# A change to a kernel

A Trainium2 kernel in Tile for eight cores. Each change is traced through the code before it is run; then its result is given, and at the end why.

## The inputs

From the reference program:

~~~python
D_MODEL = 1024
BATCH = 1
SEQ = 512
DEPTH = 1
SB_HEADS = 8
SB_HEAD_DIM = 64
SB_WIDTH = SB_HEADS * SB_HEAD_DIM
Q_BLOCK = 128
RW_HEADS = 8
RW_HEAD_DIM = 64
RW_WIDTH = RW_HEADS * RW_HEAD_DIM
DECAY_LORA = 64
ICLR_LORA = 64
GATE_LORA = 128
GN_EPS = 64e-5
D_FF = 4 * D_MODEL
PLE_DIM = 256
NORM_EPS = 1e-6
SB_COLS = 3 * SB_WIDTH
RW_COLS = 3 * RW_WIDTH + DECAY_LORA + ICLR_LORA + GATE_LORA
GATE_COLS = 2 * D_MODEL
IN_COLS = SB_COLS + RW_COLS + GATE_COLS
kernel_name = "hybrid_stickbreak_rwkv7_gated_block"
_drawn_inputs = setup_float32
def setup_float32(seed: int = 0) -> dict:
    key = jax.random.key(0)
    ks = jax.random.split(key, 26)
    nrm = lambda k, shape, fan_in: jax.random.normal(k, shape, jnp.float32) * (fan_in ** -0.5)
    gain = lambda k, shape: 1.0 + 0.02 * jax.random.normal(k, shape, jnp.float32)
    L = DEPTH
    return {
        "x": jax.random.normal(ks[0], (BATCH, SEQ, D_MODEL), jnp.float32),
        "p": jax.random.normal(ks[1], (DEPTH, BATCH, SEQ, PLE_DIM), jnp.float32),
        "attn_norm_g": gain(ks[2], (L, D_MODEL)),
        "w_in": nrm(ks[3], (L, D_MODEL, IN_COLS), D_MODEL),
        "shift_mu": jax.random.uniform(ks[4], (L, RW_COLS), jnp.float32, 0.0, 1.0),
        "decay_w0": jax.random.uniform(ks[5], (L, RW_WIDTH), jnp.float32, -3.0, 1.0),
        "decay_w2": 0.5 * nrm(ks[6], (L, DECAY_LORA, RW_WIDTH), DECAY_LORA),
        "iclr_a0": 0.1 * jax.random.normal(ks[7], (L, RW_WIDTH), jnp.float32),
        "iclr_a2": 0.5 * nrm(ks[8], (L, ICLR_LORA, RW_WIDTH), ICLR_LORA),
        "gate_g2": nrm(ks[9], (L, GATE_LORA, RW_WIDTH), GATE_LORA),
        "k_k": 0.85 + 0.02 * jax.random.normal(ks[10], (L, RW_WIDTH), jnp.float32),
        "k_a": gain(ks[11], (L, RW_WIDTH)),
        "r_k": 0.1 * jax.random.normal(ks[12], (L, RW_HEADS, RW_HEAD_DIM), jnp.float32),
        "ln_x_w": gain(ks[13], (L, RW_WIDTH)),
        "ln_x_b": 0.01 * jax.random.normal(ks[14], (L, RW_WIDTH), jnp.float32),
        "w_up_sb": nrm(ks[15], (L, SB_WIDTH, D_MODEL), SB_WIDTH),
        "w_up_rw": nrm(ks[16], (L, RW_WIDTH, D_MODEL), RW_WIDTH),
        "w_out": nrm(ks[17], (L, D_MODEL, D_MODEL), D_MODEL),
        "mlp_norm_g": gain(ks[18], (L, D_MODEL)),
        "w_ff1": nrm(ks[19], (L, D_MODEL, D_FF), D_MODEL),
        "w_ff2": nrm(ks[20], (L, D_FF, D_MODEL), D_FF),
        "ple_norm_g": gain(ks[21], (L, D_MODEL)),
        "w_ple_gate": nrm(ks[22], (L, D_MODEL, D_MODEL), D_MODEL),
        "w_ple_proj": nrm(ks[23], (L, PLE_DIM, D_MODEL), PLE_DIM),
        "final_norm_g": gain(ks[24], (D_MODEL,)),
    }
def setup_float32(seed=0):
    import zlib
    import numpy as np
    out = dict(_drawn_inputs(seed))
    spreads = {}
    factors = {'attn_norm_g': 4.111,
     'decay_w2': 4.08,
     'iclr_a0': 4.384,
     'k_k': 200.0,
     'k_a': 8.0,
     'ln_x_w': 200.0,
     'ln_x_b': 200.0,
     'mlp_norm_g': 23.814,
     'ple_norm_g': 200.0,
     'final_norm_g': 23.02,
     'p': 16.207,
     'w_ple_gate': 34.358,
     'w_ple_proj': 16.116}
    for name, (base, spread) in spreads.items():
        noise = np.random.default_rng([zlib.crc32(name.encode()), seed]).standard_normal(out[name].shape)
        drawn = base * np.exp(spread * noise) if base else spread * noise
        out[name] = __import__('jax').numpy.asarray(drawn.astype(out[name].dtype))
    for name, factor in factors.items():
        out[name] = (out[name] * factor).astype(out[name].dtype)
    return out
def setup_inputs():
    return {k: jnp.asarray(v).astype(jnp.bfloat16) for k, v in setup_float32(0).items()}
~~~

## The kernel

This version passes the check below. Parts that the changes do not touch are left out, as marked.

~~~python
import math
from contextlib import ExitStack
import numpy as np
import concourse.bass as bass
from concourse import mybir
ALU = mybir.AluOpType
ACT = mybir.ActivationFunctionType
BF = mybir.dt.bfloat16
F16 = mybir.dt.float16
F32 = mybir.dt.float32
F32R = mybir.dt.float32r
ALL = [list(range(8))]
CORES = ("core_a", "core_b", "hbm")
DC = math.exp(-0.5)
# ... lines 15 to 30 left out
def _tables():
# ... lines 32 to 35 left out
    cols["ident"] = (r == c).astype(np.float32)
    cols["up_strict"] = ((r < c) & same).astype(np.float32)
    cols["up_incl"] = ((r <= c) & same).astype(np.float32)
    cols["lo_strict"] = ((r > c) & same).astype(np.float32)
    cols["negtri"] = -(r >= c).astype(np.float32)
    cols["causal"] = (r < c).astype(np.float32)
    cols["negmask"] = -60000.0 * (r >= c).astype(np.float32)
    cols["bdones"] = same.astype(np.float32)
    cols["center"] = (r == c).astype(np.float32) - same / 64.0
    cols["mean"] = same / 64.0
    cols["lo1"] = (((r // 2) == (c // 2)) & (r > c)).astype(np.float32)
    for s in (1, 2, 4, 8, 16, 32):
        cols["up%d" % s] = (((r // (2 * s)) == (c // (2 * s))) & ((r // s) < (c // s))).astype(np.float32)
    cols["id64"] = 64.0 * (r == c)
    names = list(cols)
    return names, np.concatenate([cols[n] for n in names], axis=1).astype(np.float16)
def kernel(tc, ins, outs):
    nc = tc.nc
    out = outs[0]
    V, S, G, T = nc.vector, nc.scalar, nc.gpsimd, nc.tensor
    pid = nc.sync.partition_id()
    def mm(o, l, r, start=True, stop=True, **kw):
        return T.matmul(o, lhsT=l, rhs=r, start=start, stop=stop, **kw)
    with (
        tc.sbuf_pool(name="c", bufs=1) as cp,
        tc.sbuf_pool(name="w", bufs=1) as wp,
# ... lines 62 to 68 stand in the diff
        def bank(shape, nm):
            return ps.tile(shape, F32, name=nm, tag="bank")
        def abank(shape, nm):
            return pa_.tile(shape, F32, name=nm, tag="abank")
        NAT = "natural_log_exp_and_others"
        SIG = "sigmoid_and_others"
        S.preload_act_table_set(NAT)
        gains = cp.tile([128, 4, 8], BF, name="gains")
        mul_ = cp.tile([128, 2], BF, name="mul_")
        vec = cp.tile([64, 16], BF, name="vec")
        mu = ins["shift_mu"][0]
        ident = cp.tile([128, 128], F16, name="ident")
        G.memset(ident[:], 1.0)
        G.affine_select(out=ident[:], in_=ident[:], pattern=[[1, 128]], compare_op=ALU.is_equal,
                        fill=0.0, base=0, channel_multiplier=-1)
        xt = [dp.tile([128, 1024], BF, name=f"xt{i}", tag=f"xt{i}") for i in range(4)]
        for i in range(4):
            nc.sync.dma_start(out=xt[i][:], in_=ins["x"][0, 128 * i:128 * i + 128, :])
        S.dma_start(out=gains[:, 0, :], in_=ins["attn_norm_g"][0].rearrange("(p k) -> p k", k=8))
        S.dma_start(out=mul_[:], in_=mu[1536:1792].rearrange("(a p) -> p a", p=128))
        for j, o in enumerate((512, 0, 1024)):
            nc.sync.dma_start(out=vec[:, j:j + 1], in_=mu[bass.ds(pid * 64 + o, 64)].unsqueeze(1))
        w2a2 = cp.tile([128, 64], BF, name="w2a2")
        S.dma_start(out=w2a2[0:64, :], in_=ins["decay_w2"][0])
        S.dma_start(out=w2a2[64:128, :], in_=ins["iclr_a2"][0])
        for col, nm in ((3, "decay_w0"), (4, "iclr_a0"), (5, "k_k"), (6, "k_a")):
            G.dma_start(out=vec[:, col:col + 1], in_=ins[nm][0].unsqueeze(1))
        G.dma_start(out=vec[:, 8:9], in_=ins["r_k"][0, 0].unsqueeze(1))
        g2 = cp.tile([128, 64], BF, name="g2")
        G.dma_start(out=g2[:], in_=ins["gate_g2"][0])
        G.dma_start(out=vec[:, 9:10], in_=ins["ln_x_w"][0].unsqueeze(1))
        G.dma_start(out=vec[:, 10:11], in_=ins["ln_x_b"][0].unsqueeze(1))
        win = ins["w_in"][0].rearrange("(p kt) c -> p kt c", kt=8)
        wl = dp.tile([128, 8, 256], BF, name="wl")
        wk = dp.tile([128, 8, 64], BF, name="wk", tag="wk")
        wr = dp.tile([128, 8, 64], BF, name="wr", tag="wr")
        wv = dp.tile([128, 8, 64], BF, name="wv", tag="wv")
        wqk = dp.tile([128, 8, 128], BF, name="wqk")
        wav = dp.tile([128, 8, 64], BF, name="wav")
        wg = dp.tile([128, 8, 2, 128], BF, name="wg")
        nc.sync.dma_start(out=wl[:], in_=win[:, :, 3072:3328])
        nc.sync.dma_start(out=wk[:], in_=win[:, :, bass.ds(pid * 64 + 2048, 64)])
        nc.sync.dma_start(out=wr[:], in_=win[:, :, bass.ds(pid * 64 + 1536, 64)])
        nc.sync.dma_start(out=wv[:], in_=win[:, :, bass.ds(pid * 64 + 2560, 64)])
        names, tab = _tables()
        tab_d = nc.inline_tensor(tab, "consts_tab")
        tb = cp.tile([128, tab.shape[1]], F16, name="tb")
        nc.sync.dma_start(out=tb[:], in_=tab_d[:])
        M = {n: tb[:, 128 * i:128 * i + 128] for i, n in enumerate(names)}
        nc.sync.dma_start(out=wqk[:, :, 0:64], in_=win[:, :, bass.ds(pid * 64, 64)])
        nc.sync.dma_start(out=wqk[:, :, 64:128], in_=win[:, :, bass.ds(pid * 64 + 512, 64)])
        nc.sync.dma_start(out=wav[:], in_=win[:, :, bass.ds(pid * 64 + 1024, 64)])
        nc.sync.dma_start(out=wg[:, :, 0, :], in_=win[:, :, bass.ds(pid * 128 + 3328, 128)])
        nc.sync.dma_start(out=wg[:, :, 1, :], in_=win[:, :, bass.ds(pid * 128 + 4352, 128)])
        xo = lp.tile([64, 1024], BF, name="xo")
        nc.sync.dma_start(out=xo[:], in_=ins["x"][0, bass.ds(pid * 64, 64), :])
        po = lp.tile([64, 256], BF, name="po")
        nc.sync.dma_start(out=po[:], in_=ins["p"][0, 0])
        def wload(nm, src_ap, kt):
            t = wp.tile([128, kt, 1024 if kt != 8 or nm != "w_ff1" else 512], BF, name="t_" + nm)
            r = src_ap.rearrange("(kt p) c -> p kt c", p=128)
            for k in range(0, kt, 2):
# ... lines 131 to 133 left out
        for n, nm in enumerate(("mlp_norm_g", "ple_norm_g")):
            nc.sync.dma_start(out=gains[:, n + 1, :], in_=ins[nm][0].rearrange("(k p) -> p k", p=128))
        nc.sync.dma_start(out=gains[:, 3, :], in_=ins["final_norm_g"][:].rearrange("(k p) -> p k", p=128))
# ... lines 137 to 140 left out
        wpp = wload("w_ple_proj", ins["w_ple_proj"][0], 2)
        wpg = wload("w_ple_gate", ins["w_ple_gate"][0], 8)
        ones = cp.tile([128, 128], BF, name="ones")
        G.memset(ones[:], 1.0)
        nones = cp.tile([128, 128], F16, name="nones")
        G.memset(nones[:], -1.0)
        zeros = cp.tile([128, 128], F16, name="zeros")
        G.memset(zeros[:], 0.0)
        hT = [dp.tile([128, 8, 258], F16, name=f"hT{h}") for h in range(2)]
        G.memset(hT[0][:, :, 0:2], 0.0)
        epsb = cp.tile([128, 8], F32, name="epsb")
        for j, val in enumerate((64e-5 / 256, 1e-6, -math.log(8.0), 10.0 * math.log(2.0))):
            G.memset(epsb[:, j:j + 1], val)
        scm = cp.tile([128, 256], F32, name="scm")
        G.memset(scm[:], 1.0)
        G.memset(scm[:].rearrange("p (c t) -> p c t", t=64)[:, :, 0:1], 0.0)
        e1 = dp.tile([128, 4, 65], F32, name="e1")
        G.memset(e1[:, :, 0:1], 1.0)
# ... lines 159 to 282 stand in the diff
        V.scalar_tensor_tensor(bneg[:], kkn[:], -1.0, ic[:], op0=ALU.mult, op1=ALU.mult)
# ... lines 284 to 445 stand in the diff
                for j in range(4):
                    mm(ptm[:, g, j, :], src[hs, j, 128 * g:128 * g + 128], ident[hs, hs])
# ... lines 448 to 465 stand in the diff
            mm(pP[hs, g % 2], tt[:, g, 1, :], kbm[:, g, 1])
        dw = dp.tile([128, 4, 64], F32, name="dw")
        for h in range(2):
            hs = slice(64 * h, 64 * h + 64)
            G.tensor_tensor(dw[hs], ident[hs, hs].unsqueeze(1).broadcast_to([64, 4, 64]),
                            e1[hs, :, 64:65].broadcast_to([64, 4, 64]), op=ALU.mult)
        Pc = dp.tile([128, 4, 64], F16, name="Pc")
        V.tensor_tensor(Pc[:], pP[:].rearrange("p a b c -> p (a b) c"), dw[:], op=ALU.add)
        pQ = bank([128, 4, 64], "pQ")
        mm(pQ[:].rearrange("p a b -> p (a b)"), zeros[:], src[:, 0, :], skip_group_check=True)
        for c in range(7):
            n = c + 1
            hn = slice(64 * (n // 4), 64 * (n // 4) + 64)
            g, e = c // 2, c % 2
            mm(pQ[hn, n % 4, :], kbm[:, g, 0, e, :], rh[:, g, 2, :], start=False, skip_group_check=True)
            mm(pQ[hn, n % 4, :], kbm[:, g, 1, e, :], tt[:, g, 0, :], start=False, skip_group_check=True)
        pG = bank([128, 2, 128], "pG")
        for g in range(4):
            hs = slice(64 * (g // 2), 64 * (g // 2) + 64)
            mm(pG[hs, g % 2], tt[:, g, 1, :], ab[:, g, 1, :])
        Gc = dp.tile([128, 256], F16, name="Gc")
        V.tensor_tensor(Gc[:], pG[:].rearrange("p a b -> p (a b)"), ar[:, 1, :].bitcast(F32), op=ALU.add)
        pY = bank([128, 256], "pY")
        mm(pY[:], zeros[:], src[:, 0, :], skip_group_check=True)
        st = dp.tile([128, 4, 64], F16, name="st")
        for c in range(7):
            hc = slice(64 * (c // 4), 64 * (c // 4) + 64)
            n = c + 1
            hn = slice(64 * (n // 4), 64 * (n // 4) + 64)
            if c > 0:
                mm(pQ[hn, n % 4, :], Pc[hc, c % 4, :], st[hc, c % 4, :], start=False, skip_group_check=True)
            V.tensor_copy(st[hn, n % 4, :], pQ[hn, n % 4, :])
            ts = slice(64 * (n % 4), 64 * (n % 4) + 64)
            mm(pY[hn, ts], st[hn, n % 4, :], Gc[hn, ts], start=False, skip_group_check=True)
            if c < 4:
                g = c
                hs = slice(64 * (g // 2), 64 * (g // 2) + 64)
# ... lines 503 to 508 stand in the diff
        gg = dp.tile([128, 256], F32, name="gg", tag="wr")
        S.copy(gg[:], pg[:])
        pvb = bank([128, 4], "pvb")
        mm(pvb[:, 0:3], idup[:].rearrange("p a b -> p (a b)"), vec[:, 8:11])
# ... lines 513 to 530 stand in the diff
            o = lp.tile([128, 4, 64], F16, name=nm)
            r2 = recv[:].rearrange("p (k e) f -> p k e f", e=2)
            V.tensor_copy(o[0:64], r2[:, :, 0, :])
            S.copy(o[64:128], r2[:, :, 1, :])
            pu = bank([128, 8, 64], nm + "p")
            for ct in range(8):
                for kt in range(4):
                    mm(pu[:, ct, :], wt[:, kt, 128 * ct:128 * ct + 128], o[:, kt, :], start=kt == 0, stop=kt == 3)
            return pu
        ys = dp.tile([128, 256], F16, name="ys")
        V.tensor_copy(ys[:], pY[:])
        pc = bank([128, 256], "pc")
        mm(pc[:], M["center"], ys[:])
        sq = dp.tile([128, 256], BF, name="sq")
        S.square(sq[:], pc[:])
        pvv = bank([128, 256], "pvv")
        mm(pvv[:], M["mean"], sq[:])
        lv = dp.tile([128, 256], F32, name="lv", tag="kk2")
        S.activation(lv[:], pvv[:], ACT.Ln, bias=epsb[:, 0:1])
        rv = dp.tile([128, 256], F32, name="rv", tag="n2")
        S.activation(rv[:], lv[:], ACT.Exp, scale=-0.5)
        rg = dp.tile([128, 256], F32, name="rg", tag="rn")
        V.tensor_tensor(rg[:], rv[:], wgn[:], op=ALU.mult)
        o1 = dp.tile([128, 256], F32, name="o1", tag="sw")
        V.tensor_tensor(o1[:], pc[:], rg[:], op=ALU.mult)
        ow = dp.tile([64, 8, 64], F16, name="ow", tag="kkn")
        for h in range(2):
            hs = slice(64 * h, 64 * h + 64)
            V.tensor_tensor(ow[:, 4 * h:4 * h + 4, :], c4(o1[hs, :]), c4(bvg[hs, :]), op=ALU.add)
        owr = lp.tile([64, 8, 64], F16, name="owr")
        a2a(owr[:], ow[:], "R p S f -> S p R f")
        S.preload_act_table_set(SIG)
        gs = lp.tile([128, 2, 8, 64], F16, name="gs", tag="yr1")
        S.activation(gs[:], gr[:], ACT.Sigmoid)
        S.preload_act_table_set(NAT)
        pus = up(oar, wus, "osT")
        msb = lp.tile([128, 8, 64], F32, name="msb")
# ... lines 568 to 570 left out
        dp = tok.enter_context(tc.sbuf_pool(name="e", bufs=1, reuse_waits="tile"))
# ... lines 572 to 575 left out
        V.tensor_tensor(mg[:], mrw[:], msb[:], op=ALU.add)
        def proj(wt, rhs, nm):
            o = bank([128, 8, 64], nm)
            for ct in range(8):
                for kt in range(8):
                    mm(o[:, ct, :], wt[:, kt, 128 * ct:128 * ct + 128], rhs[:, kt, :], start=kt == 0, stop=kt == 7)
# ... lines 582 to 584 left out
        V.tensor_tensor(x1[:], px1[:], xoT[:], op=ALU.add)
        def norm(x, gi, nm, bias):
            sq = dp.tile([128, 8, 64], BF, name=nm + "q")
            S.square(sq[:], x[:])
            xg_ = dp.tile([128, 8, 64], F32, name=nm + "g")
            V.tensor_tensor(xg_[:], x[:], gf[:, gi, :].unsqueeze(2).broadcast_to([128, 8, 64]), op=ALU.mult)
            pss = bank([128, 64], nm + "p")
            for kt in range(8):
                mm(pss[:], ones[:], sq[:, kt, :], start=kt == 0, stop=kt == 7)
            l = dp.tile([128, 64], F32, name=nm + "l")
            S.activation(l[:], pss[:], ACT.Ln, scale=1.0 / 1024, bias=epsb[:, 1:2])
            r = dp.tile([128, 64], F32, name=nm + "r")
            if bias is None:
                S.activation(r[:], l[:], ACT.Exp, scale=-0.5)
            else:
                S.activation(r[:], l[:], ACT.Exp, scale=-0.5, bias=bias)
            h = dp.tile([128, 8, 64], F16, name=nm + "h")
            V.tensor_tensor(h[:], xg_[:], r[:].unsqueeze(1).broadcast_to([128, 8, 64]), op=ALU.mult)
            return h
        h2 = norm(x1, 1, "n2", epsb[:, 2:3])
        ha = lp.tile([128, 8, 8, 64], F16, name="ha", tag="big")
# ... lines 606 to 616 left out
        with tc.collective(replica_groups=ALL, shared_outs=[t[:] for t in yr], sems=4) as cc:
            def arrive(q):
                cc.wait_inc(cc.sems[q], inc, acquire=[yr[q][:]])
            for q in range(4):
                yq = dp.tile([128, 2, 512], F16, name=f"yq{q}")
                for c in range(2):
                    ct = 2 * q + c
# ... lines 624 to 630 left out
                inc = cc.remote_dma_broadcast_einops(yr[q][:], yq[:].rearrange("p c (s f) -> p c s f", s=8),
                                                     remote_sem=cc.sems[q], rearrange="R p c S f -> S p R c f")
# ... lines 633 to 657 left out
        for kt in range(8):
# ... lines 659 to 664 left out
        for a in range(2):
# ... lines 666 to 668 left out
            hs = slice(64 * a, 64 * a + 64)
# ... lines 670 to 679 left out
~~~

## The check

Each version is built for the chip and then run in the instruction-level simulator with its race detector on. The run must end, and the outputs must be finite and agree with the reference within bounds. A version can fail by a data race, a semaphore race, a deadlock, NaN or inf, wrong values, a read of memory that it has not written, or a refusal by the build. The simulator fills memory that was never written with NaN and refuses most reads of bytes that still belong to an earlier tile. Tile gives a tile its slot at its first write; tiles of one tag take their slots in the order in which the code first writes them, while other ready work may be reordered; a deadlock over slots is found when the kernel is built. The race detector takes semaphore waits and drains, with what follows from them, as order. Queue order serves between TensorE's matmuls and transposes, except in the row-tile case below; on another engine it does not order a compute instruction's write after an earlier compute instruction's read, whatever the distance. It also counts as data races, when nothing orders them, two engines on one PSUM bank and 32-partition quadrant, reads included; two matmuls from different row tiles of one tiling mode into one bank and quadrant; and two Pool instructions in which different Q7 cores both read or both write the same 16 partitions, the cores being counted from each operand's start partition. A wait on an engine's compute instruction covers its earlier compute instructions. Most reads of SBUF or PSUM bytes last written under another tensor's name are refused, padding included.

## Change 1, to the kernel above

~~~diff
--- before.py
+++ after.py
@@ -62,7 +62,7 @@
         tc.sbuf_pool(name="l", bufs=1) as lp,
         tc.psum_pool(name="ps", bufs=5) as ps,
         tc.psum_pool(name="pa", bufs=3) as pa_,
-        tc.manual_schedule(engines={mybir.EngineType.Activation}),
+        tc.manual_schedule(engines={mybir.EngineType.Activation, mybir.EngineType.DVE, mybir.EngineType.PE}),
     ):
         head = ExitStack()
         dp = head.enter_context(tc.sbuf_pool(name="d", bufs=1))
@@ -159,124 +159,154 @@
         kbm = dp.tile([128, 4, 2, 2, 64], F16, name="kbm")
         G.memset(kbm[:], 0.0)
         gf = cp.tile([128, 4, 8], F32, name="gf")
-        V.tensor_copy(gf[:, 0, :], gains[:, 0, :])
         muf = cp.tile([128, 2], F32, name="muf")
-        V.tensor_copy(muf[:], mul_[:])
         omu = cp.tile([128, 2], F32, name="omu")
-        V.tensor_scalar(omu[:], mul_[:], -1.0, 1.0, op0=ALU.mult, op1=ALU.add)
         idup = cp.tile([64, 2, 64], F16, name="idup")
-        V.tensor_copy(idup[:], ident[0:64, 0:64].unsqueeze(1).broadcast_to([64, 2, 64]))
         idr = cp.tile([128, 128], F32R, name="idr")
-        V.tensor_copy(idr[:], ident[:])
+        bdr = cp.tile([128, 128], F32R, name="bdr")
         ss = dp.tile([128, 4], F32, name="ss")
         rs = dp.tile([128, 4], F32, name="rs")
-        for i in range(4):
-            junk = dp.tile([128, 1024], BF, name="junk", tag="junk", bufs=1)
-            if i % 2 == 0:
-                S.activation(junk[:], xt[i][:], ACT.Square, accum_out=ss[:, i:i + 1])
-            else:
-                junk2 = dp.tile([128, 1024], BF, name="junk2", tag="junk2", bufs=1)
-                V.scalar_tensor_tensor(junk2[:], xt[i][:], 1.0, xt[i][:], op0=ALU.mult, op1=ALU.mult,
-                                       accum_out=ss[:, i:i + 1])
-            if i % 2 == 0:
-                continue
-            q = slice(i - 1, i + 1)
+        junk = [dp.tile([128, 1024], BF, name=f"junk{n}", tag=f"junk{n}") for n in range(2)]
+        dg = [dp.tile([128, 128], F16, name=f"dg{t}") for t in range(4)]
+        def sq_act(i):
+            S.activation(junk[0][:], xt[i][:], ACT.Square, accum_out=ss[:, i:i + 1])
+        def sq_dve(i):
+            V.scalar_tensor_tensor(junk[1][:], xt[i][:], 1.0, xt[i][:], op0=ALU.mult, op1=ALU.mult,
+                                   accum_out=ss[:, i:i + 1])
+        def rstd(q):
             S.activation(rs[:, q], ss[:, q], ACT.Ln, scale=1.0 / 1024, bias=epsb[:, 1:2])
             S.activation(rs[:, q], rs[:, q], ACT.Exp, scale=-0.5)
-            for t in (i - 1, i):
-                dg = dp.tile([128, 128], F16, name="dg", tag="dg", bufs=4)
-                V.tensor_scalar(dg[:], ident[:], rs[:, t:t + 1], None, op0=ALU.mult)
-                xv = xt[t][:].rearrange("p (c k) -> p k c", k=8)
-                for a in range(2):
-                    pt = abank([128, 4, 128], "pt")
-                    for k in range(4):
-                        mm(pt[:, k, :], xv[:, 4 * a + k, :], dg[:])
-                    h, o = t // 2, 128 * (t % 2) + 2
-                    dst = hT[h][:, 4 * a:4 * a + 4, o:o + 128]
-                    if a == 1 and t != 1:
-                        for k in range(4):
-                            S.mul(dst[:, k], pt[:, k, :], gf[:, 0, 4 + k:5 + k])
-                    else:
-                        V.tensor_tensor(dst, pt[:], gf[:, 0, 4 * a:4 * a + 4].unsqueeze(2).broadcast_to([128, 4, 128]),
-                                        op=ALU.mult)
-            if i == 1:
-                V.tensor_copy(hT[1][:, :, 0:2], hT[0][:, :, 256:258])
+        def diag(t):
+            V.tensor_scalar(dg[t][:], ident[:], rs[:, t:t + 1], None, op0=ALU.mult)
+        def transpose(t, a, on_act):
+            xv = xt[t][:].rearrange("p (c k) -> p k c", k=8)
+            pt = (abank if a else bank)([128, 4, 128], "pt")
+            for k in range(4):
+                mm(pt[:, k, :], xv[:, 4 * a + k, :], dg[t][:])
+            h, o = t // 2, 128 * (t % 2) + 2
+            dst = hT[h][:, 4 * a:4 * a + 4, o:o + 128]
+            if on_act:
+                for k in range(4):
+                    S.mul(dst[:, k], pt[:, k, :], gf[:, 0, 4 * a + k:4 * a + k + 1])
+            else:
+                V.tensor_tensor(dst, pt[:], gf[:, 0, 4 * a:4 * a + 4].unsqueeze(2).broadcast_to([128, 4, 128]),
+                                op=ALU.mult)
+        sq_act(0)
+        sq_dve(1)
+        V.tensor_copy(gf[:, 0, :], gains[:, 0, :])
+        rstd(slice(0, 2))
+        sq_act(2)
+        diag(0)
+        diag(1)
+        sq_act(3)
+        rstd(slice(2, 4))
+        transpose(0, 0, False)
+        transpose(0, 1, False)
+        transpose(1, 0, False)
+        transpose(1, 1, False)
+        V.tensor_copy(hT[1][:, :, 0:2], hT[0][:, :, 256:258])
+        diag(2)
+        diag(3)
+        transpose(2, 0, False)
+        transpose(2, 1, True)
+        transpose(3, 0, False)
+        transpose(3, 1, True)
         S.preload_act_table_set(SIG)
+        V.tensor_copy(muf[:], mul_[:])
+        V.tensor_scalar(omu[:], mul_[:], -1.0, 1.0, op0=ALU.mult, op1=ALU.add)
+        V.tensor_copy(idup[:], ident[0:64, 0:64].unsqueeze(1).broadcast_to([64, 2, 64]))
         vf = cp.tile([128, 16], F32, name="vf")
         om = cp.tile([128, 8], F32, name="om")
+        def shifter(col, src_, osrc, nm):
+            m = dp.tile([128, 2, 128], F32R, name=nm)
+            G.tensor_scalar(m[:, 0], ident[:], src_[:, col:col + 1], None, op0=ALU.mult)
+            G.tensor_scalar(m[:, 1], ident[:], osrc[:, col:col + 1], None, op0=ALU.mult)
+            return m
+        def lora_mm(c0, nm, mk):
+            u = mk([128, 512], nm)
+            for h in range(2):
+                for kt in range(8):
+                    mm(u[:, 256 * h:256 * h + 256], wl[:, kt, c0:c0 + 128], hT[h][:, kt, 2:258],
+                       start=kt == 0, stop=kt == 7)
+            raw = dp.tile([128, 514], F32R, name=nm + "r", tag="lorat", bufs=2)
+            S.copy(raw[:, 2:514], u[:])
+            return raw
+        def lora_shift(raw, m, nm, mk):
+            o = mk([128, 512], nm)
+            G.memset(raw[:, 0:2].bitcast(F32), 0.0)
+            mm(o[:], m[:, 1], raw[:, 2:514], start=True, stop=False)
+            mm(o[:], m[:, 0], raw[:, 1:513], start=False, stop=True)
+            return o
+        def half_mm(wt, nm, mk):
+            u = mk([128, 257], nm)
+            for h in range(2):
+                for kt in range(8):
+                    mm(u[64 * h:64 * h + 64, :], wt[:, kt, :], hT[h][:, kt, 1:258],
+                       start=kt == 0, stop=kt == 7)
+            raw = dp.tile([128, 258], F32R, name=nm + "r", tag="halfr", bufs=3)
+            S.copy(raw[:, 1:258], u[:])
+            return raw
+        def half_shift(raw, m, nm, mk):
+            o = mk([128, 256], nm)
+            mm(o[:], m[:, 1], raw[:, 2:258], start=True, stop=False)
+            mm(o[:], m[:, 0], raw[:, 1:257], start=False, stop=True)
+            return o
+        def c4(t):
+            return t.rearrange("p (c t) -> p c t", t=64)
+        shl = [shifter(n, muf, omu, f"shl{n}") for n in range(2)]
+        raw_wa = lora_mm(0, "xwa", bank)
         pvf = bank([128, 16], "pvf")
         mm(pvf[:, 0:7], idup[:].rearrange("p a b -> p (a b)"), vec[:, 0:7])
         V.tensor_copy(vf[:, 0:7], pvf[:, 0:7])
         V.tensor_scalar(om[:, 0:7], vf[:, 0:7], -1.0, 1.0, op0=ALU.mult, op1=ALU.add)
-        def lora_mm(c0, nm):
-            u = bank([128, 512], nm)
-            for h in range(2):
-                for kt in range(8):
-                    mm(u[:, 256 * h:256 * h + 256], wl[:, kt, c0:c0 + 128], hT[h][:, kt, 2:258],
-                       start=kt == 0, stop=kt == 7)
-            return u
-        def lora_shift(u, col, nm):
-            tmp = dp.tile([128, 513], F32, name=nm + "t", tag="lorat", bufs=1)
-            G.memset(tmp[:, 0:1], 0.0)
-            S.mul(tmp[:, 1:513], u[:], muf[:, col:col + 1])
-            us = dp.tile([128, 512], F32, name=nm + "s", tag="loras", bufs=1)
-            V.scalar_tensor_tensor(us[:], u[:], omu[:, col:col + 1], tmp[:, 0:512], op0=ALU.mult, op1=ALU.add)
-            return us
-        def half_mm(wt, nm):
-            u = bank([128, 257], nm)
-            for h in range(2):
-                for kt in range(8):
-                    mm(u[64 * h:64 * h + 64, :], wt[:, kt, :], hT[h][:, kt, 1:258],
-                       start=kt == 0, stop=kt == 7)
-            return u
-        def half_shift(u, col, nm):
-            tmp = dp.tile([128, 256], F32, name=nm + "t", tag="halft", bufs=2)
-            S.mul(tmp[:], u[:, 0:256], vf[:, col:col + 1])
-            us = dp.tile([128, 256], F32, name=nm + "s")
-            V.scalar_tensor_tensor(us[:], u[:, 1:257], om[:, col:col + 1], tmp[:], op0=ALU.mult, op1=ALU.add)
-            return us
-        def c4(t):
-            return t.rearrange("p (c t) -> p c t", t=64)
-        xwa = lora_shift(lora_mm(0, "xwa"), 0, "xwa")
+        shh = [shifter(n, vf, om, f"shh{n}") for n in range(3)]
+        raw_xg = lora_mm(128, "xg", abank)
+        xwa = lora_shift(raw_wa, shl[0], "xwas", bank)
         txw = dp.tile([128, 512], F16, name="txw")
         S.activation(txw[0:64, :], xwa[0:64, :], ACT.Tanh)
         V.tensor_copy(txw[64:128, :], xwa[64:128, :])
-        uk = half_shift(half_mm(wk, "uk"), 0, "uk")
+        raw_k = half_mm(wk, "uk", bank)
+        xg = lora_shift(raw_xg, shl[1], "xgs", abank)
         pw = bank([128, 256], "pw")
         for h in range(2):
             mm(pw[64 * h:64 * h + 64, :], w2a2[0:64, :], txw[0:64, 256 * h:256 * h + 256])
+        pa = bank([128, 256], "pa")
+        for h in range(2):
+            mm(pa[64 * h:64 * h + 64, :], w2a2[64:128, :], txw[64:128, 256 * h:256 * h + 256])
         sw = dp.tile([128, 256], F32, name="sw", tag="sw")
         S.activation(sw[:], pw[:], ACT.Sigmoid, bias=vf[:, 3:4])
-        pa = bank([128, 256], "pa")
-        for h in range(2):
-            mm(pa[64 * h:64 * h + 64, :], w2a2[64:128, :], txw[64:128, 256 * h:256 * h + 256])
+        cs = dp.tile([128, 256], F32, name="cs", tag="cs")
+        V.tensor_tensor_scan(cs[:], scm[:], sw[:], 0.0, op0=ALU.mult, op1=ALU.add)
         ic = dp.tile([128, 256], F32, name="ic")
         S.activation(ic[:], pa[:], ACT.Sigmoid, bias=vf[:, 4:5])
-        cs = dp.tile([128, 256], F32, name="cs", tag="cs")
-        V.tensor_tensor_scan(cs[:], scm[:], sw[:], 0.0, op0=ALU.mult, op1=ALU.add)
-        xgu = lora_mm(128, "xg")
-        xg = lora_shift(xgu, 1, "xg")
         sxg = dp.tile([128, 512], F16, name="sxg")
         S.activation(sxg[:], xg[:], ACT.Sigmoid)
         S.preload_act_table_set(NAT)
-        S.activation(e1[:, :, 1:65], c4(cs[:]), ACT.Exp, scale=-DC)
+        uk = half_shift(raw_k, shh[0], "uks", bank)
+        raw_r = half_mm(wr, "ur", bank)
         kk2 = dp.tile([128, 256], F32R, name="kk2", tag="kk2")
         S.activation(kk2[:], uk[:], ACT.Square, scale=vf[:, 5:6])
-        bdr = cp.tile([128, 128], F32R, name="bdr")
         V.tensor_copy(bdr[:], M["bdones"])
-        pn = bank([128, 256], "pn")
+        V.tensor_copy(idr[:], ident[:])
+        raw_v = half_mm(wv, "uv", bank)
+        pn = abank([128, 256], "pn")
         mm(pn[:], bdr[:], kk2[:])
         n2 = dp.tile([128, 256], F32, name="n2", tag="n2")
         V.tensor_scalar(n2[:], pn[:], 1e-24, None, op0=ALU.max)
-        e2 = dp.tile([128, 256], F32, name="e2")
-        S.activation(e2[:], cs[:], ACT.Exp, scale=DC)
         S.activation(n2[:], n2[:], ACT.Ln, scale=float(2.0 ** 20))
         rn = dp.tile([128, 256], F32, name="rn", tag="rn")
         S.activation(rn[:], n2[:], ACT.Exp, scale=-0.5, bias=epsb[:, 3:4])
-        ur = half_shift(half_mm(wr, "ur"), 1, "ur")
-        uv = half_shift(half_mm(wv, "uv"), 2, "uv")
+        S.activation(e1[:, :, 1:65], c4(cs[:]), ACT.Exp, scale=-DC)
+        e2 = dp.tile([128, 256], F32, name="e2")
+        S.activation(e2[:], cs[:], ACT.Exp, scale=DC)
+        t1 = dp.tile([128, 256], F32, name="t1", tag="wk")
+        V.tensor_scalar(t1[:], ic[:], vf[:, 6:7], om[:, 6:7], op0=ALU.mult, op1=ALU.add)
+        ke = dp.tile([128, 256], F32, name="ke")
+        V.tensor_tensor(ke[:], uk[:], t1[:], op=ALU.mult)
         kkn = dp.tile([128, 256], F32, name="kkn", tag="kkn")
         V.scalar_tensor_tensor(kkn[:], uk[:], vf[:, 5:6], rn[:], op0=ALU.mult, op1=ALU.mult)
+        ur = half_shift(raw_r, shh[1], "urs", bank)
+        uvp = half_shift(raw_v, shh[2], "uvs", abank)
         ar = dp.tile([128, 2, 256], F32R, name="ar")
         V.tensor_tensor(c4(ar[:, 0, :]), c4(kkn[:]), e1[:, :, 0:64], op=ALU.mult)
         bneg = dp.tile([128, 256], F32, name="bneg")
@@ -284,162 +314,110 @@
         bt = dp.tile([128, 256], F32R, name="bt")
         V.tensor_tensor(bt[:], bneg[:], e2[:], op=ALU.mult)
         V.scalar_tensor_tensor(c4(ar[:, 1, :]), c4(ur[:]), 1.0 / 16, e1[:, :, 1:65], op0=ALU.mult, op1=ALU.mult)
-        gt = dp.tile([128, 2, 512], F16, name="gt", tag="junk")
-        for a in range(2):
+        rke = dp.tile([128, 256], F32R, name="rke")
+        V.tensor_tensor(rke[:], ur[:], ke[:], op=ALU.mult)
+        src = dp.tile([128, 4, 256], F16, name="src", tag="junk1")
+        S.copy(src[:, 1, :], uvp[:])
+        gt = dp.tile([128, 2, 512], F16, name="gt", tag="junk0")
+        def gate(a):
             pgt = abank([128, 512], "pgt")
             for h in range(2):
                 for kt in range(8):
-                    mm(pgt[:, 256 * h:256 * h + 256], wg[:, kt, a, :], hT[h][:, kt, 2:258], start=kt == 0, stop=kt == 7)
+                    mm(pgt[:, 256 * h:256 * h + 256], wg[:, kt, a, :], hT[h][:, kt, 2:258],
+                       start=kt == 0, stop=kt == 7)
             S.copy(gt[:, a, :], pgt[:])
         pqk = abank([128, 512], "pqk")
         for h in range(2):
             for kt in range(8):
                 mm(pqk[:, 256 * h:256 * h + 256], wqk[:, kt, :], hT[h][:, kt, 2:258], start=kt == 0, stop=kt == 7)
-        pva = abank([128, 4, 64], "pva")
-        for i in range(4):
-            for kt in range(8):
-                mm(pva[:, i, :], hT[i // 2][:, kt, 2 + 128 * (i % 2):130 + 128 * (i % 2)], wav[:, kt, :], start=kt == 0, stop=kt == 7)
         qT = dp.tile([64, 512], F16, name="qT")
         kT = dp.tile([64, 512], F16, name="kT")
         S.mul(qT[:], pqk[0:64, :], 0.125)
         S.copy(kT[:], pqk[64:128, :])
-        va = dp.tile([128, 4, 64], F16, name="va")
-        S.copy(va[:], pva[:])
         mar = tb[:, 128:384].rearrange("p (a t) -> p a t", a=2)
         ab = dp.tile([128, 4, 2, 128], F16, name="ab")
         ak = dp.tile([128, 4, 2, 128], F16, name="ak")
-        al = dp.tile([128, 4, 128], F16, name="al")
         def mb(n, k):
             return M[n].unsqueeze(1).broadcast_to([128, k, 128])
         tm = [dp.tile([128, 2, 128], F16, name=f"tm{h}") for h in range(2)]
         tmT = [dp.tile([128, 2, 128], F16, name=f"tmT{h}") for h in range(2)]
         LEV = (2, 4, 8, 16, 32)
         msk = [{s: dp.tile([128, 2, 128], F16, name=f"msk{h}_{s}") for s in LEV} for h in range(2)]
+        kt_ = dp.tile([128, 256], F32R, name="kt_")
+        pls, pbs = [], []
         for h in range(2):
             hs = slice(64 * h, 64 * h + 64)
-            q = slice(2 * h, 2 * h + 2)
             pl = bank([128, 2, 128], "pl")
             pb = bank([128, 2, 2, 128], "pb")
             for g in range(2):
                 ts = slice(128 * g, 128 * g + 128)
-                mm(pb[:, g], bt[hs, ts], ar[hs, :, ts])
+                mm(pl[:, g], ar[hs, 0, ts], bt[hs, ts])
             for g in range(2):
                 ts = slice(128 * g, 128 * g + 128)
-                mm(pl[:, g], ar[hs, 0, ts], bt[hs, ts])
-            V.tensor_tensor(ab[:, q], pb[:], mar.unsqueeze(1).broadcast_to([128, 2, 2, 128]), op=ALU.mult)
-            V.tensor_tensor(al[:, q], pl[:], mb("lo_strict", 2), op=ALU.mult)
+                mm(pb[:, g], bt[hs, ts], ar[hs, :, ts])
+            pls.append(pl)
+            pbs.append(pb)
+        for h in range(2):
+            q = slice(2 * h, 2 * h + 2)
+            V.tensor_tensor(tm[h][:], pls[h][:], mb("lo1", 2), op=ALU.mult)
+            V.tensor_tensor(ab[:, q], pbs[h][:], mar.unsqueeze(1).broadcast_to([128, 2, 2, 128]), op=ALU.mult)
+            V.tensor_tensor(tm[h][:], tm[h][:], mb("ident", 2), op=ALU.add)
             V.tensor_tensor(msk[h][2][:], ab[:, q, 0, :], mb("up2", 2), op=ALU.mult)
-            V.tensor_tensor(tm[h][:], al[:, q], mb("lo1", 2), op=ALU.mult)
-            V.tensor_tensor(tm[h][:], tm[h][:], mb("ident", 2), op=ALU.add)
             V.tensor_tensor(tmT[h][:], ab[:, q, 0, :], mb("up1", 2), op=ALU.mult)
             V.tensor_tensor(tmT[h][:], tmT[h][:], mb("ident", 2), op=ALU.add)
-        for s in LEV[1:]:
+            G.tensor_tensor(msk[h][4][:], ab[:, q, 0, :], mb("up4", 2), op=ALU.mult)
+        G.tensor_tensor(kt_[:], ke[:], e2[:], op=ALU.mult)
+        for s in LEV[2:]:
             for h in range(2):
                 G.tensor_tensor(msk[h][s][:], ab[:, 2 * h:2 * h + 2, 0, :], mb("up%d" % s, 2), op=ALU.mult)
-        def attention():
-            sps, ws = {}, {}
-            for j in (3, 2, 1, 0):
-                n = 512 - 128 * j
-                pz = abank([128, 512], f"pz{j}")
-                z = pz[:, 0:n]
-                mm(z, kT[:, 128 * j:128 * j + 128], qT[:, 128 * j:512], skip_group_check=True)
-                az = dp.tile([128, 512], F32, name="az", tag=f"xt{j % 2}")
-                S.activation(az[:, 0:n], z, ACT.Abs)
-                yield
-                S.activation(az[:, 0:n], az[:, 0:n], ACT.Exp, scale=-1.0)
-                yield
-                S.activation(az[:, 0:n], az[:, 0:n], ACT.Ln, bias=1.0)
-                sp = dp.tile([128, n], F16, name=f"sp{j}")
-                V.scalar_tensor_tensor(sp[:], z, 0.0, az[:, 0:n], op0=ALU.max, op1=ALU.add)
-                V.tensor_tensor(sp[:, 0:128], sp[:, 0:128], M["causal"], op=ALU.mult)
-                sps[j] = sp
-                mm(z, M["negtri"], sp[:], start=False, skip_group_check=True)
-                mm(pz[:, 0:128], M["ident"], M["negmask"], start=False, skip_group_check=True)
-                for jj in range(j + 1, 4):
-                    mm(pz[:, 128 * (jj - j):n], nones[:], sps[jj][:], start=False, skip_group_check=True)
-                yield
-                w = dp.tile([128, n], F16, name=f"wt{j}")
-                S.activation(w[:], z, ACT.Exp)
-                ws[j] = w
-                yield
-            po_ = abank([64, 512], "po_")
-            for j in range(4):
-                mm(po_[:, 128 * j:512], va[:, j, :], ws[j][:], start=j == 0, stop=j == 3, skip_group_check=True)
-            S.copy(oa[:].rearrange("p a b -> p (a b)"), po_[:])
-            yield
+        va = dp.tile([128, 4, 64], F16, name="va")
         oa = dp.tile([64, 8, 64], F16, name="oa")
-        att = attention()
-        for s in LEV:
-            pz = [bank([128, 2, 128], f"pzz{h}") for h in range(2)]
-            zs = [dp.tile([128, 2, 128], F16, name="z", tag=f"z{h}", bufs=2) for h in range(2)]
-            for h in range(2):
-                for g in range(2):
-                    mm(pz[h][:, g], msk[h][s][:, g, :], tm[h][:, g, :])
-                V.tensor_tensor(zs[h][:], pz[h][:], mb("ident", 2), op=ALU.add)
-            for h in range(2):
-                pt2 = bank([128, 2, 2, 128], f"pt2{h}")
-                for g in range(2):
-                    mm(pt2[:, 0, g], zs[h][:, g, :], tmT[h][:, g, :])
-                if s < 32:
-                    for g in range(2):
-                        mm(pt2[:, 1, g], tmT[h][:, g, :], zs[h][:, g, :])
-                ntT = dp.tile([128, 2, 128], F16, name="ntT", tag=f"ntT{h}", bufs=2)
-                S.copy(ntT[:], pt2[:, 0])
-                if s < 32:
-                    nt = dp.tile([128, 2, 128], F16, name="nt", tag=f"nt{h}", bufs=2)
-                    V.tensor_copy(nt[:], pt2[:, 1])
-                    tm[h] = nt
-                tmT[h] = ntT
-            next(att, None)
-            next(att, None)
-        def a2a(dst, src_ap, pat):
-            with tc.collective(replica_groups=ALL, shared_outs=[dst], sems=1) as cc:
-                inc = cc.remote_dma_broadcast_einops(dst, src_ap, remote_sem=cc.sems[0], rearrange=pat)
-                cc.wait_inc(cc.sems[0], inc, acquire=[dst])
-        def gather(dst, src_ap, pat):
-            with tc.collective(replica_groups=ALL, shared_outs=[dst], sems=1) as cc:
-                inc = cc.remote_dma_broadcast_einops(dst, src_ap, remote_sem=cc.sems[0], repeat=pat)
-                cc.wait_inc(cc.sems[0], inc, acquire=[dst])
-        gr = lp.tile([128, 2, 8, 64], F16, name="gr")
-        a2a(gr[:], gt[:].rearrange("p g (s f) -> p g s f", s=8), "R p g S f -> S p g R f")
-        V.tensor_copy(gf[:, 1:4, :], gains[:, 1:4, :])
-        pxo = abank([128, 8, 64], "pxo")
-        for ct in range(8):
-            mm(pxo[:, ct, :], xo[:, 128 * ct:128 * ct + 128], M["ident"][0:64, 0:64])
-        xoT = lp.tile([128, 8, 64], F32, name="xoT")
-        S.copy(xoT[:], pxo[:])
-        ppo = abank([128, 2, 64], "ppo")
-        for ct in range(2):
-            mm(ppo[:, ct, :], po[:, 128 * ct:128 * ct + 128], M["ident"][0:64, 0:64])
-        poT = lp.tile([128, 2, 64], BF, name="poT")
-        S.copy(poT[:], ppo[:])
-        pj = abank([128, 8, 64], "pj")
-        for ct in range(8):
-            for kt in range(2):
-                mm(pj[:, ct, :], wpp[:, kt, 128 * ct:128 * ct + 128], poT[:, kt, :], start=kt == 0, stop=kt == 1)
-        pjs = lp.tile([128, 8, 64], F32, name="pjs")
-        S.copy(pjs[:], pj[:])
-        t1 = dp.tile([128, 256], F32, name="t1", tag="wk")
-        V.tensor_scalar(t1[:], ic[:], vf[:, 6:7], om[:, 6:7], op0=ALU.mult, op1=ALU.add)
-        ke = dp.tile([128, 256], F32, name="ke")
-        V.tensor_tensor(ke[:], uk[:], t1[:], op=ALU.mult)
-        kt_ = dp.tile([128, 256], F32R, name="kt_")
-        V.tensor_tensor(kt_[:], ke[:], e2[:], op=ALU.mult)
+        sps, ws, azs, pzs = {}, {}, {}, {}
+        def att_z(j):
+            n = 512 - 128 * j
+            pzs[j] = abank([128, 512], f"pz{j}")
+            mm(pzs[j][:, 0:n], kT[:, 128 * j:128 * j + 128], qT[:, 128 * j:512], skip_group_check=True)
+        def att_abs(j):
+            n = 512 - 128 * j
+            azs[j] = dp.tile([128, 512], F32, name="az", tag=f"xt{j % 2}")
+            S.activation(azs[j][:, 0:n], pzs[j][:, 0:n], ACT.Abs)
+        def att_exp(j):
+            az = azs[j][:, 0:512 - 128 * j]
+            S.activation(az, az, ACT.Exp, scale=-1.0)
+        def att_ln(j):
+            az = azs[j][:, 0:512 - 128 * j]
+            S.activation(az, az, ACT.Ln, bias=1.0)
+        def att_sp(j):
+            n = 512 - 128 * j
+            sp = dp.tile([128, n], F16, name=f"sp{j}")
+            V.scalar_tensor_tensor(sp[:], pzs[j][:, 0:n], 0.0, azs[j][:, 0:n], op0=ALU.max, op1=ALU.add)
+            G.tensor_tensor(sp[:, 0:128], sp[:, 0:128], M["causal"], op=ALU.mult)
+            sps[j] = sp
+        def att_acc(j):
+            n = 512 - 128 * j
+            pz = pzs[j]
+            mm(pz[:, 0:128], M["ident"], M["negmask"], start=False, skip_group_check=True)
+            for jj in range(j + 1, 4):
+                mm(pz[:, 128 * (jj - j):n], nones[:], sps[jj][:], start=False, skip_group_check=True)
+            mm(pz[:, 0:n], M["negtri"], sps[j][:], start=False, skip_group_check=True)
+        def att_w(j):
+            n = 512 - 128 * j
+            ws[j] = dp.tile([128, n], F16, name=f"wt{j}")
+            S.activation(ws[j][:], pzs[j][:, 0:n], ACT.Exp)
+        att_z(3)
+        att_abs(3)
+        att_exp(3)
+        att_ln(3)
+        rh = dp.tile([128, 4, 3, 64], F16, name="rh")
         wc = e1[:, :, 64:65].broadcast_to([128, 4, 64])
-        src = dp.tile([128, 4, 256], F16, name="src")
-        G.tensor_copy(src[:, 0, :], ar[:, 0, :].bitcast(F32))
-        G.tensor_copy(src[:, 1, :], uv[:])
-        V.tensor_tensor(c4(src[:, 2, :]), c4(kt_[:].bitcast(F32)), wc, op=ALU.mult)
-        V.tensor_tensor(c4(src[:, 3, :]), c4(bt[:].bitcast(F32)), wc, op=ALU.mult)
-        for h in range(2):
+        def k_pairs(h):
             hs = slice(64 * h, 64 * h + 64)
             pk = bank([128, 2, 2, 128], "pk")
             for g in range(2):
                 ts = slice(128 * g, 128 * g + 128)
                 mm(pk[:, g], kt_[hs, ts], ar[hs, :, ts])
             V.tensor_tensor(ak[:, 2 * h:2 * h + 2], pk[:], mar.unsqueeze(1).broadcast_to([128, 2, 2, 128]), op=ALU.mult)
-        rh = dp.tile([128, 4, 3, 64], F16, name="rh")
-        for h in range(2):
+        def tokmaj(h):
             hs = slice(64 * h, 64 * h + 64)
             ptm = bank([128, 2, 4, 64], "ptm")
             for g in range(2):
@@ -448,18 +426,66 @@
             q = slice(2 * h, 2 * h + 2)
             S.copy(rh[:, q, 1:3, :], ptm[:, :, 0:2, :])
             V.tensor_copy(kbm[0:64, q, :, 0, :], ptm[0:64, :, 2:4, :])
-            V.tensor_copy(kbm[64:128, q, :, 1, :], ptm[64:128, :, 2:4, :])
+            S.copy(kbm[64:128, q, :, 1, :], ptm[64:128, :, 2:4, :])
+        def va_proj():
+            pva = abank([128, 4, 64], "pva")
+            for i in range(4):
+                for kt in range(8):
+                    mm(pva[:, i, :], hT[i // 2][:, kt, 2 + 128 * (i % 2):130 + 128 * (i % 2)], wav[:, kt, :],
+                       start=kt == 0, stop=kt == 7)
+            S.copy(va[:], pva[:])
+        def sources():
+            V.tensor_copy(src[:, 0, :], ar[:, 0, :].bitcast(F32))
+            V.tensor_tensor(c4(src[:, 2, :]), c4(kt_[:].bitcast(F32)), wc, op=ALU.mult)
+            G.tensor_tensor(c4(src[:, 3, :]), c4(bt[:].bitcast(F32)), wc, op=ALU.mult)
+        fill = {
+            2: [lambda: (att_sp(3), att_z(2), att_abs(2)), lambda: (att_acc(3), att_exp(2), att_ln(2)),
+                lambda: (sources(), gate(0))],
+            4: [lambda: (att_sp(2), att_w(3)), lambda: (att_z(1), att_abs(1)),
+                lambda: (att_acc(2), att_exp(1), k_pairs(0))],
+            8: [lambda: (att_ln(1), att_w(2)), lambda: (att_sp(1), gate(1)), lambda: (k_pairs(1), att_z(0))],
+            16: [lambda: (att_acc(1), att_abs(0)), lambda: (att_exp(0), att_w(1)), lambda: (att_ln(0), tokmaj(0))],
+            32: [lambda: (att_sp(0), va_proj()), lambda: att_acc(0), lambda: (att_w(0), tokmaj(1))],
+        }
+        for s in LEV:
+            pz = [bank([128, 2, 128], f"pzz{h}") for h in range(2)]
+            zs = [dp.tile([128, 2, 128], F16, name="z", tag=f"z{h}", bufs=2) for h in range(2)]
+            for h in range(2):
+                if h == 1:
+                    mm(pz[h][:], M["ident"], mb("ident", 2), start=True, stop=False, skip_group_check=True)
+                for g in range(2):
+                    mm(pz[h][:, g], msk[h][s][:, g, :], tm[h][:, g, :], start=h == 0, stop=True,
+                       skip_group_check=h == 1)
+            V.tensor_tensor(zs[0][:], pz[0][:], mb("ident", 2), op=ALU.add)
+            S.copy(zs[1][:], pz[1][:])
+            fill[s][0]()
+            pt2 = [bank([128, 2, 2, 128], f"pt2{h}") for h in range(2)]
+            for h in range(2):
+                if s < 32:
+                    for g in range(2):
+                        mm(pt2[h][:, 1, g], tmT[h][:, g, :], zs[h][:, g, :])
+                for g in range(2):
+                    mm(pt2[h][:, 0, g], zs[h][:, g, :], tmT[h][:, g, :])
+            fill[s][1]()
+            for h in range(2):
+                if s < 32:
+                    nt = dp.tile([128, 2, 128], F16, name="nt", tag=f"nt{h}", bufs=2)
+                    V.tensor_copy(nt[:], pt2[h][:, 1])
+                    tm[h] = nt
+                ntT = dp.tile([128, 2, 128], F16, name="ntT", tag=f"ntT{h}", bufs=2)
+                S.copy(ntT[:], pt2[h][:, 0])
+                tmT[h] = ntT
+            fill[s][2]()
         pav = bank([128, 4, 64], "pav")
         for g in range(4):
             mm(pav[:, g, :], ak[:, g, 0, :], rh[:, g, 2, :])
         V.tensor_copy(rh[:, :, 0, :], pav[:])
-        next(att, None)
         tt = dp.tile([128, 4, 2, 64], F16, name="tt")
         for h in range(2):
             ptt = bank([128, 2, 2, 64], "ptt")
             for g in range(2):
                 mm(ptt[:, g], tmT[h][:, g, :], rh[:, 2 * h + g, 0:2, :])
-            V.tensor_copy(tt[:, 2 * h:2 * h + 2], ptt[:])
+            (S.copy if h else V.tensor_copy)(tt[:, 2 * h:2 * h + 2], ptt[:])
         pP = bank([128, 2, 2, 64], "pP")
         for g in range(4):
             hs = slice(64 * (g // 2), 64 * (g // 2) + 64)
@@ -503,6 +529,36 @@
                 ts = slice(128 * (g % 2), 128 * (g % 2) + 128)
                 mm(pY[hs, ts], rh[:, g, 2, :], ak[:, g, 1, :], start=False, skip_group_check=True)
                 mm(pY[hs, ts], tt[:, g, 0, :], ab[:, g, 1, :], start=False, skip_group_check=True)
+        po_ = abank([64, 512], "po_")
+        for j in range(4):
+            mm(po_[:, 128 * j:512], va[:, j, :], ws[j][:], start=j == 0, stop=j == 3, skip_group_check=True)
+        S.copy(oa[:].rearrange("p a b -> p (a b)"), po_[:])
+        def a2a(dst, src_ap, pat):
+            with tc.collective(replica_groups=ALL, shared_outs=[dst], sems=1) as cc:
+                inc = cc.remote_dma_broadcast_einops(dst, src_ap, remote_sem=cc.sems[0], rearrange=pat)
+                cc.wait_inc(cc.sems[0], inc, acquire=[dst])
+        def gather(dst, src_ap, pat):
+            with tc.collective(replica_groups=ALL, shared_outs=[dst], sems=1) as cc:
+                inc = cc.remote_dma_broadcast_einops(dst, src_ap, remote_sem=cc.sems[0], repeat=pat)
+                cc.wait_inc(cc.sems[0], inc, acquire=[dst])
+        gr = lp.tile([128, 2, 8, 64], F16, name="gr")
+        a2a(gr[:], gt[:].rearrange("p g (s f) -> p g s f", s=8), "R p g S f -> S p g R f")
+        pxo = abank([128, 8, 64], "pxo")
+        for ct in range(8):
+            mm(pxo[:, ct, :], xo[:, 128 * ct:128 * ct + 128], M["ident"][0:64, 0:64])
+        xoT = lp.tile([128, 8, 64], F32, name="xoT")
+        S.copy(xoT[:], pxo[:])
+        ppo = abank([128, 2, 64], "ppo")
+        for ct in range(2):
+            mm(ppo[:, ct, :], po[:, 128 * ct:128 * ct + 128], M["ident"][0:64, 0:64])
+        poT = lp.tile([128, 2, 64], BF, name="poT")
+        S.copy(poT[:], ppo[:])
+        pj = abank([128, 8, 64], "pj")
+        for ct in range(8):
+            for kt in range(2):
+                mm(pj[:, ct, :], wpp[:, kt, 128 * ct:128 * ct + 128], poT[:, kt, :], start=kt == 0, stop=kt == 1)
+        pjs = lp.tile([128, 8, 64], F32, name="pjs")
+        S.copy(pjs[:], pj[:])
         pg = bank([128, 256], "pg")
         for h in range(2):
             mm(pg[64 * h:64 * h + 64, :], g2[:], sxg[:, 256 * h:256 * h + 256])
@@ -513,18 +569,14 @@
         V.tensor_copy(vf[:, 8:11], pvb[:, 0:3])
         rkm = cp.tile([128, 128], F32R, name="rkm")
         V.tensor_scalar(rkm[:], M["bdones"], vf[:, 8:9], None, op0=ALU.mult)
-        rke = dp.tile([128, 256], F32R, name="rke", tag="cs")
-        V.tensor_tensor(rke[:], ur[:], ke[:], op=ALU.mult)
         pbn = bank([128, 256], "pbn")
         mm(pbn[:], rkm[:], rke[:])
         bv = dp.tile([128, 256], F32, name="bv", tag="wv")
-        V.tensor_tensor(bv[:], pbn[:], uv[:], op=ALU.mult)
+        V.tensor_tensor(bv[:], pbn[:], src[:, 1, :], op=ALU.mult)
         bvg = dp.tile([128, 256], F32, name="bvg")
         V.scalar_tensor_tensor(bvg[:], bv[:], vf[:, 10:11], gg[:], op0=ALU.add, op1=ALU.mult)
         wgn = dp.tile([128, 256], F32, name="wgn")
         V.tensor_scalar(wgn[:], gg[:], vf[:, 9:10], None, op0=ALU.mult)
-        for _ in att:
-            pass
         oar = lp.tile([64, 8, 64], F16, name="oar")
         a2a(oar[:], oa[:], "R p S f -> S p R f")
         def up(recv, wt, nm):
~~~

### Trace

1. Hunks in order.
   - Header: DVE and PE join Activation in `manual_schedule`.
   - Setup: `gf`, `muf`, `omu`, `idup`, `idr` copies move. Norm and transposes become explicit calls, `pt` alternating `bank`/`abank`.
   - Token shift: `shl`/`shh` F32R matrices, `raw` tiles (`lorat` 2, `halfr` 3), shifted results in PSUM (`xwa`, `xg`, `uk`, `ur`, `uvp`).
   - Masks: `al` goes; `pls`/`pbs` hold four banks; some work moves to Pool.
   - Attention generator becomes `att_*` functions in a `fill` table. `k_pairs`, `tokmaj`, `va_proj`, `sources`, `gate` join it.
   - Inverse loop: `pz[1]` gains identity on PE.
   - The block with `a2a`, `gather`, `gr`, `pxo`, `ppo`, `pj` moves after the state loop.
   - Tail: `rke` gets its own tile; `bv` reads `src[:, 1, :]`.

2. Fixed order on PE, DVE and Activation: can a first write wait for a tile whose last reader comes later in that order? `bank` has 5 slots and `abank` 3. Early part: `uk` lives until `kkn`, and `raw_r`, `raw_v` are evacuated at once by `S.copy`. With `ur` written at most about three `bank` tiles live. `xg` ends at `sxg`, before `pn`; `pn` ends at `n2`, and `uvp` ends at `S.copy(src[:, 1, :], uvp[:])`. Then `pl0, pb0, pl1, pb1` make four, all after the last reads of `uk` and `ur`. No excess here.

3. The same count for the inverse loop.
   - s=2: `pz3` is live from `att_z(3)`, `att_z(2)` makes two, and `gate(0)` makes three; `S.copy(gt[:, a, :], pgt[:])` frees it.
   - s=4: `att_w(3)` frees `pz3` before `att_z(1)`, leaving `pz2, pz1`.
   - s=8: `att_w(2)` frees `pz2`; `gate(1)` beside `pz1` is two; `att_z(0)` is two.
   - s=16: `att_w(1)` frees `pz1`. s=32: `va_proj` beside `pz0` is two.
   - `bank`: two `pz` evacuated, then two `pt2`, then one `pk` or `ptm`. At most four even with overlap.
   Later, `po_`, `pxo`, `ppo`, `pj` are each copied out straight after writing. The slot orders have no cycle.

4. Data order within attention. For j=3: z, abs, exp, ln, `att_sp(3)`, then `att_acc(3)`, then `att_w(3)` in the next trip. For j=0: `att_z(0)` at s=8, abs/exp/ln at 16, sp, acc, w at 32. Every `att_acc(j)` finds `sps[jj]` for jj>j. Tag `xt1` serves az3 then az1: `att_abs(1)` follows `att_sp(3)`, az3's last reader. Tag `xt0` serves az2 then az0 the same way. Closed.

5. Accumulation bits. In `pz[1]`, the identity matmul has `start=True` over 256 columns and the two mask matmuls `start=False`, so they add. For `pz[0]`, `start=h == 0` is True for each g with a single matmul; the Trainium skill page on PSUM says `first_mm` clears bits and not data, so g=0's finished result survives. `pt2` has only single matmuls. `att_acc` adds onto bits the z matmul set. Sound.

6. Row tiles. `pl`/`pb` for h=0 use partitions 0–63 and h=1 uses 64–127, in distinct tiles; `pk` and `ptm` are likewise one tile per h. No tile sees two row tiles from these lines.

7. Unwritten edges of `raw`. In `half_mm` columns 1:258 are written; the shift reads 2:258 and 1:257, so column 0 is never read. In `lora_mm` 2:514 is written, the memset covers 0:2, and the reads are 2:514 and 1:513. Every read column has a writer under its own name.

8. Operand legality. `shifter`, `sources` and the Pool part of `att_sp` take SBUF operands only, so Pool stays off PSUM. `kkn`, `ke`, `rke` and the `ar[:, 1]` product each take one PSUM tensor, `uk` or `ur`; the rest is SBUF. `txw` is filled from `xwa` by Activation on 0–63 and DVE on 64–127, different quadrants. Legal.

9. Reused tags. `gt` on `junk0` follows the three squares written there; `src` on `junk1` follows `sq_dve(1)`. `t1` on `wk` follows `half_mm(wk, ...)`, `gg` on `wr` and `bv` on `wv` follow their matmuls. `src[:, 1, :]` is written by Activation before `bv` reads it. Each sequence has its reader before its new writer.

10. Space. Gone: `lorat` 2052, `loras` 2048, `halft` 2048, three `us` 3072, `al` 1024, separate `src` 2048, total 12292 bytes. New: `lorat` 4112, `halfr` 3096, five shifters 5120, `rke` 1024, total 13352. Growth is about 1 KiB plus padding; the whole total cannot be formed from the printed lines.

11. Removed and moved writes of `gf`, which has shape [128, 4, 8]. Before, two writers existed: `V.tensor_copy(gf[:, 0, :], gains[:, 0, :])` and, after `a2a(gr...)`, `V.tensor_copy(gf[:, 1:4, :], gains[:, 1:4, :])`. After, is the second one still present? The setup keeps only row 0. The moved block runs `gr`, `a2a(gr[:]...)`, then directly `pxo = abank(...)`; the copy of rows 1:4 stood between those lines and is a minus line without a plus counterpart. The tail hunk has none either. The DMAs still fill `gains[:, 1..3, :]`, but those are BF tiles of another name.

12. Who reads rows 1:4 of `gf`? `h2 = norm(x1, 1, "n2", epsb[:, 2:3])` runs `V.tensor_tensor(xg_[:], x[:], gf[:, gi, :].unsqueeze(2)...)` with gi=1. That reads 8 floats per partition at bytes 32–63 of `gf`, which nothing printed writes. Could a left-out line write them? Those lines are unchanged, and the passing version had its own copy for this purpose; nothing printed suggests a second one. `gf` sits in pool `cp` with one buffer, and no earlier write of rows 1:4 under that name is printed. The bytes hold the simulator's NaN filling.

13. Weighing: slots, accumulation and edges close. The read of `gf[:, 1, :]` happens on every schedule and comes before any final value. The forecast is a read of never-written memory; NaN is the neighbouring label, and a left-out writer would be the only escape.

Verdict before the run: it reads memory that it has not written, or goes out of bounds (chance of passing: 5 in 100).

### Result

The version read memory that it had not written, or went out of bounds.

~~~text
concourse.bass_interp.WorkerFailure: Worker process crashed during simulation: 1 (exit code 1), 2 (exit code 1), 3 (exit code 1), 4 (exit code 1), 5 (exit code 1), 6 (exit code 1), 7 (exit code 1), 8 (exit code 1)
Worker 1 raised RuntimeError: Attempt to read data for sbuf tensor gf_220 (id: 42) accessed memory that's uninitialized
(The other workers' errors are in this exception's `raised`, and on stderr.)
~~~

## Trying a fix

Steps 11 and 12 found this fault. The message's `gf_220` is `gf`, whose rows 1:4 lost their only printed writer; number 42 is the simulator's id. The run reports the refused read, raised by Worker 1, rather than NaN. The repair restores that copy before `norm` reads it.

~~~diff
--- before.py
+++ after.py
@@ -544,4 +544,5 @@
         gr = lp.tile([128, 2, 8, 64], F16, name="gr")
         a2a(gr[:], gt[:].rearrange("p g (s f) -> p g s f", s=8), "R p g S f -> S p g R f")
+        V.tensor_copy(gf[:, 1:4, :], gains[:, 1:4, :])
         pxo = abank([128, 8, 64], "pxo")
         for ct in range(8):
~~~

The copy gives rows 1, 2 and 3 a writer under the name `gf`, ahead of every norm in the fixed DVE order. It waits only for the `gains` DMAs, takes no new tile or PSUM slot, and touches no bytes of row 0. The main risk is a second fault that the refused read hid: a race or a wrong value in the tail, in code after the first norm. Slots and space already passed the build. Chance of passing: 85 in 100.

The patched version passed the check.

The pass confirms that restoring the writer of rows 1:4 cures the fault, and that nothing behind the refused read fails the check; the patched version was not run on a chip. The copy carries data the norms need, so it is neither extra order nor a silenced check. It gives up no part of the change. Which instruction was refused, the run does not show. No other printed place needs the same mend.

## Why change 1 failed

The deciding rule, from the stated check, is that most reads of bytes never written are refused, those by a `V.tensor_tensor` among them; filling `gains`, a different tile, does not write `gf`. Before the change the copy between `a2a(gr[:], ...)` and `pxo` protected the norms. On a chip the norm would multiply by whatever SBUF held there, so the result would be wrong (from the code; not run).

The trace in hindsight. Step 11 decided it, and step 12 followed the missing rows to the first printed reader.

Step 9 holds: "`src` on `junk1` follows `sq_dve(1)`" is right, and "the three squares written there" for `junk0` are `sq_act(0)`, `sq_act(2)` and `sq_act(3)`.

Step 3 counts one too few in "At most four even with overlap": when PE runs ahead, both `pt2` tiles can still wait for their `ntT` copies on Activation while `pk` and the next trip's two `pz` tiles are written, which makes five. Five is what `bank` has, so its conclusion stands.

Step 12 left open whether an omitted line writes the rows; the refused read and the pass of the patched version, which differs by one line, settle that none did in time. The pass also agrees with the closures on slots, accumulation and tags, as far as the simulator checks them.

To carry over. When a block is moved by removing and re-adding it, match every removed write against an added one, row range by row range, and look for later readers of any row left without a writer.
